# A change to a kernel

A Trainium2 kernel in raw Bass. Each change is traced through the code before it is run; then its result is given, and at the end why.

## The inputs

From the reference program:

~~~python
D_MODEL = 1024
BATCH = 1
SEQ = 256
DEPTH = 2
GRID_W = 64
CTX_LEN = 256
D_MIX = D_MODEL
HEAD_DIM = 64
CONV_CH = D_MIX // 4
CONV_K = 3
ATT_HEADS = D_MIX // 2 // HEAD_DIM
ATT_KV_HEADS = 2
ATT_GROUP = ATT_HEADS // ATT_KV_HEADS
WINDOW = 128
BLOCK = 128
GLA_HEADS = D_MIX // 4 // HEAD_DIM
GLA_DK = HEAD_DIM
GLA_DV = HEAD_DIM
GLA_RANK = 16
GLA_NORMALIZER = 16.0
GLA_CHUNK = 32
D_FF = ((8 * D_MODEL + 3 * 256 - 1) // (3 * 256)) * 256
N_MOD = 6
ROPE_BASE = 10000.0
EPS = 1e-6
COL_SIZES = (CONV_CH, CONV_CH, CONV_CH,
             ATT_HEADS * HEAD_DIM, ATT_KV_HEADS * HEAD_DIM, ATT_KV_HEADS * HEAD_DIM,
             GLA_HEADS * GLA_DK, GLA_HEADS * GLA_DK, GLA_HEADS * GLA_DV, GLA_HEADS * GLA_DV,
             2 * GLA_RANK)
N_IN = sum(COL_SIZES)
COL_SPLITS = tuple(int(v) for v in np.cumsum(COL_SIZES)[:-1])
N_MEM = 256
MLSTM_HEADS = 4
MLSTM_HEAD_DIM = D_MODEL // 16
MLSTM_WIDTH = MLSTM_HEADS * MLSTM_HEAD_DIM
MLSTM_CHUNK = 64
MLSTM_CONV = 4
def setup_inputs(seed=0):
    out = dict(first_inputs(seed))
    for name, value in second_inputs(seed + 1).items():
        if name != "x":
            out[name + "_2"] = value
    return out
def setup_inputs(seed=0):
    import zlib
    import numpy as np
    out = dict(_drawn_inputs(seed))
    spreads = {}
    factors = {'attn_sink': 3.886,
     'gla_norm_g': 3.989,
     'mlstm_b_i_2': 51.435,
     'conf_ln_b_2': 3.094,
     'norm_xattn_w_2': 3.54,
     'norm_final_w_2': 8.481,
     'mlstm_norm_w_2': 3.621}
    for name, (base, spread) in spreads.items():
        noise = np.random.default_rng([zlib.crc32(name.encode()), seed]).standard_normal(out[name].shape)
        drawn = base * np.exp(spread * noise) if base else spread * noise
        out[name] = __import__('jax').numpy.asarray(drawn.astype(out[name].dtype))
    for name, factor in factors.items():
        out[name] = (out[name] * factor).astype(out[name].dtype)
    return out
~~~

## The kernel

This version passes the check below. Parts that the changes do not touch are left out, as marked.

~~~python
from contextlib import ExitStack
import numpy as np
import concourse.bass as bass
from concourse import mybir
F32 = mybir.dt.float32
F32R = mybir.dt.float32r
U8 = mybir.dt.uint8
ALU = mybir.AluOpType
ACT = mybir.ActivationFunctionType
AX = mybir.AxisListType
P = 128
D = 1024
KT = D // P
T = 256
TT = T // P
EPS = 1e-6
DEPTH = 2
FF = 2816
FT = FF // P
HD = 64
N_EXP = 8
PIECE = 2048
SLOTS = 6
SPLITS = 3
AHEAD = 2
# ... lines 26 to 31 stand in the diff
               ln_w=2, ln_b=2, norm_x=8, norm_mem=8, norm_ffn=8)
def vector_columns():
    at, n = {}, 0
    for layer in range(DEPTH):
# ... lines 36 to 38 left out
    for layer in range(DEPTH):
# ... lines 40 to 46 left out
VEC, N_VEC = vector_columns()
# ... lines 48 to 53 left out
LEVELS = 7
N_FIRST = CONST["pair"][1]
WINDOWS = (MOD_PIECES, 2 * MOD_PIECES - EARLY - MOD_PIECES)
IN_SPLITS = 11
CONV_AT = 7
# ... lines 59 to 65 stand in the diff
def split_place(s):
    kinds = stream_kinds()
    at = [n for n, kind in enumerate(kinds) if kind == "split"]
    return at[s] if s < len(at) else s - len(at) + len(kinds)
def build(nc, A, y_out):
    with ExitStack() as ctx:
# ... lines 72 to 79 left out
        xT = sb("xT", [P, KT, 2 * T])
# ... lines 81 to 83 left out
        hT = sb("hT", [P, KT, 2 * T], over="h_lo")
        mixT = sb("mixT", [P, KT, 2 * T])
        mix_lo = sb("mix_lo", [P, KT, 2 * T], F32R, over="mixT")
        Z = sb("Z", [P, FT * 2 * T])
        Zr = sb("Zr", [P, FT * 2 * T], F32R, over="Z")
        tok = sb("tok", [P, 4 * 384])
        ring = sb("ring", [P, SLOTS, PIECE])
# ... lines 91 to 93 left out
        vec = sb("vec", [P, N_VEC])
        lvl_mask = sb("lvl_mask", [P, LEVELS, P], U8)
        gate_w = sb("gate_w", [64, DEPTH, 256])
        modT = sb("modT", [P, DEPTH, 48, 2])
        a1 = sb("a1", [P, DEPTH, 2, KT, 2])
        c_in = sb("c_in", [P, KT * 2])
        c_mat = sb("c_mat", [P, KT, 32])
# ... lines 101 to 106 left out
        bank = [psum[:, i, :] for i in range(8)]
# ... lines 108 to 110 left out
        def const(name, lo=0, hi=None):
            a, b = CONST[name]
            return cst[:, a + lo:(b if hi is None else a + hi)]
        def v(name, layer=0, lo=0, hi=None):
            a, b = VEC[name, layer]
            return vec[:, a + lo:(b if hi is None else a + hi)]
        sems, seen = {}, {}
        def sem(name):
            if name not in sems:
                sems[name] = ctx.enter_context(nc.semaphore(name))
            return sems[name]
        def await_next(e, name, n=1):
            k = seen[e.engine, name] = seen.get((e.engine, name), 0) + n
            e.wait_ge(sem(name), k)
# ... lines 125 to 128 left out
        def link(e, ins):
            name = f"own_{str(e.engine).split('.')[-1]}"
            ins.then_inc(sem(name), 1)
            await_next(e, name)
        def phase_end(e):
            me = {nc.tensor.engine: "pe", nc.scalar.engine: "act", nc.vector.engine: "dve"}[e.engine]
            e.drain().then_inc(sem(f"phase_{me}"), 1)
            for other in ("pe", "act", "dve"):
# ... lines 137 to 143 stand in the diff
            n, s = stream["n"], stream["s"]
            stream["n"] += 1
            stream["s"] += 1
            pe.wait_ge(sem("piece_split"), s + 1 + it * LOOP)
            return ring_hi[:, s % SPLITS, :], ring_lo[:, n % SLOTS, :]
        def whole_slot(pe):
            n = stream["n"]
            stream["n"] += 1
            pe.wait_ge(sem(f"piece_in_{n % SLOTS}"), 16 * (n // SLOTS + 1))
            return ring[:, n % SLOTS, :]
        def split_ahead(e, who, more=1, it=0, upto=None):
            wanted[who] = wanted.get(who, AHEAD) + more
            end = wanted[who] if upto is None else min(wanted[who], upto)
            for s in range(splits.get(who, 0), end):
                n = split_place(s)
                raw, hi, lo = ring[:, n % SLOTS, :], ring_hi[:, s % SPLITS, :], ring_lo[:, n % SLOTS, :]
                if who == "act":
                    e.wait_ge(sem(f"piece_in_{n % SLOTS}"), 16 * (n // SLOTS + 1) + it * (16 * LOOP // SLOTS))
                    if s >= SPLITS:
                        e.wait_ge(sem("piece_used"), split_place(s - SPLITS) + 1 + it * LOOP)
                    e.activation(hi, raw, ACT.Copy).then_inc(sem("piece_rounded"), 1)
                else:
                    e.wait_ge(sem("piece_rounded"), s + 1 + it * LOOP)
                    e.tensor_tensor(lo, raw, hi.bitcast(F32), ALU.subtract).then_inc(sem("piece_split"), 1)
            splits[who] = end
        def mm(pe, *args, last_of=None, **kw):
            ins = pe.matmul(*args, **kw)
            if last_of:
                ins.then_inc(sem(last_of), 1)
            elif stream["release"]:
                ins.then_inc(sem("piece_used"), 1)
                stream["release"] = False
            return ins
# ... lines 177 to 255 left out
        def copy(out, n, scale=1.0):
            return [("copy", out, scale, 0, n)]
        def feature_major(outs, a, b, scale=1.0, rows_=P):
# ... lines 259 to 264 left out
        def token_major(outs, first=0, lo=0, n=256, held="new"):
# ... lines 266 to 272 left out
            return res
        def pe_mean(pe, b, tiles, n0, n1, last_of="mean_square"):
# ... lines 275 to 281 stand in the diff
                   last_of=last_of if k == tiles[-1] else None)
            advance(pe, "squared", KT)
        def act_square(act, k, n0, n1, gains=None):
# ... lines 285 to 287 left out
            ins.then_inc(sem("squared"), 1)
        def act_squares(act, n0, n1):
            for k in range(KT):
                act_square(act, k, n0, n1)
        def dve_sum_squares(dve, k, n0, n1, last, gained=False):
            dve.wait_ge(sem("squared"), base(dve, "squared") + k + 1)
            ins = dve.tensor_tensor(hT[:, k, n0:n1], hT[:, k - 1, n0:n1], hT[:, k, n0:n1], ALU.add)
# ... lines 295 to 301 stand in the diff
            def step(act, g):
                if g == 0:
                    act.preload_act_table_set("natural_log")
# ... lines 305 to 315 left out
        def act_rms(act, b, n0, n1, tile=0):
            await_next(act, "mean_square")
            rs = mixT[:, tile, n0:n1]
            link(act, act.activation(rs, bank[b][:, n0:n1], ACT.Ln, bias=EPS))
            act.activation(rs, rs, ACT.Exp, scale=-0.5).then_inc(sem("inverse_rms"), 1)
        def act_apply_tile(act, segments, k):
            await_next(act, "normed")
            for a, b, gain, shift, rs in segments:
                hi, z = a_hi[:, k, a:b], hT[:, k, a:b]
                if shift is None:
                    ins = act.activation(hi, z, ACT.Copy)
                else:
                    ins = act.activation(hi, z, ACT.Identity, bias=shift(k))
            ins.then_inc(sem("h_rounded"), 1)
        def dve_norm_tile(dve, segments, k):
            for a, b, gain, shift, rs in segments:
                ins = dve.scalar_tensor_tensor(hT[:, k, a:b], xT[:, k, a:b], gain(k), rs, ALU.mult, ALU.mult)
            ins.then_inc(sem("normed"), 1)
        def dve_rest_tile(dve, segments, k, ready):
            await_next(dve, "h_rounded")
            for a, b, gain, shift, rs in segments:
                hi, lo, z = a_hi[:, k, a:b].bitcast(F32), h_lo[:, k, a:b], hT[:, k, a:b]
                if shift is None:
                    ins = dve.tensor_tensor(lo, z, hi, ALU.subtract)
                else:
                    ins = dve.scalar_tensor_tensor(lo, z, shift(k), hi, ALU.add, ALU.subtract)
            ins.then_inc(sem(ready), 1)
        def act_apply(act, segments):
            for k in range(KT):
                act_apply_tile(act, segments, k)
        def dve_apply(dve, segments):
            for k in range(KT):
                dve_norm_tile(dve, segments, k)
                if k:
                    dve_rest_tile(dve, segments, k - 1, "h_split")
            dve_rest_tile(dve, segments, KT - 1, "h_split")
# ... lines 352 to 356 left out
        def dve_later_half(dve, segment, first, ready="late_split"):
# ... lines 358 to 363 left out
        rs_last = hT[:, 0, T:2 * T]
        def pe_last_norm(pe, pre):
            for k in range(KT):
# ... lines 367 to 384 stand in the diff
                if k % 4 == 3:
                    ins.then_inc(sem("y_ready"), 1)
        def act_split_mix(act, tiles, n):
            for k in tiles:
                act.activation(a_hi[:, k, 0:n], mixT[:, k, 0:n], ACT.Copy).then_inc(sem("mix_rounded"), 1)
# ... lines 390 to 402 left out
        def up_parts(run, f):
            first = (4 if run == 1 else 0) + 2 * (f % 2)
# ... lines 405 to 567 left out
                        ins.then_inc(sem("turned"), 1)
# ... lines 569 to 612 left out
                        act.wait_ge(sem("turned"), td + 2 * j + e + 1)
# ... lines 614 to 638 left out
                            dve.wait_ge(sem("turned"), td + 2 * (i - BUF) + e + 1)
# ... lines 640 to 680 left out
                        pool.wait_ge(sem("turned"), td + 2 * (i - BUF) + e + 1)
# ... lines 682 to 709 left out
                  + ["act", "act"] + ["dve", "dve", "act", "dve"])
        in_outs = [0, 0]
# ... lines 712 to 745 stand in the diff
                lo = 8 + 24 * i
                if 2 * p <= lo < 2 * (p + n):
                    ins = dve.scalar_tensor_tensor(a1[:, layer, i, :, :], modT[:, layer, lo:lo + 8, :], 1.0,
                                                   v(name, layer).unsqueeze(2).to_broadcast([P, KT, 2]),
                                                   ALU.add, ALU.mult)
                    link(dve, ins)
        IN_HEADS = (range(EARLY, EARLY + 12), range(MOD_PIECES + EARLY, MOD_PIECES + EARLY + 4))
        IN_LEVELS = (range(IN_HEADS[0].stop, MOD_PIECES + EARLY), range(IN_HEADS[1].stop, 2 * MOD_PIECES))
        def pe_first(pe):
# ... lines 755 to 792 stand in the diff
                if i < n:
                    pe_mod_piece(pe, IN_HEADS[layer][i])
# ... lines 795 to 802 left out
        def b1_segment(layer, which, s, tile=0):
            return (s * T, (s + 1) * T, (lambda k: a1[:, layer, which, k, s:s + 1]),
                    (lambda k: modT[:, layer, 24 * which + k, s:s + 1]), mixT[:, tile, s * T:(s + 1) * T])
# ... lines 806 to 809 left out
        def pe_context_mean(pe):
            pe.wait_ge(sem("squared"), base(pe, "squared") + 5)
            pe_mean(pe, 4, (3, 4, 5, 6, 7), T, 2 * T)
# ... lines 813 to 817 left out
        def dve_x_norm(dve, f):
            if f == X_ROOT + 1:
                await_next(dve, "inverse_rms")
# ... lines 821 to 841 left out
        def act_in_steps(act, layer):
            def step(g):
                if g in (GATES_IN + 1, GATES_IN + 2):
                    act_log_sigmoid(act, Z[:, 1024 * (g - GATES_IN - 1):1024 * (g - GATES_IN)])
                if g == TURNS + 1:
                    await_next(act, "values_turned")
                    act.activation(tok[:, :].rearrange("p (t n) -> p t n", t=4)[:, :, 0:P],
                                   bank[7].rearrange("p (t n) -> p t n", t=4), ACT.Copy).then_inc(sem("values_taken"), 1)
                if g == DECAYS:
                    act_gla_decays(act)
                if g == DECAYS + 1:
                    act.preload_act_table_set("exp_and_others")
# ... lines 854 to 859 stand in the diff
                if g == GATES_IN - 1:
                    dve_gla_gates(dve)
# ... lines 862 to 974 left out
        def pe_gla_levels(pe, layer):
            tiles = range(4 if layer == 0 else 2)
            rd = base(pe, "gram_read")
            for t in tiles:
                if t == 3:
                    pe.wait_ge(sem("gram_read"), rd + 1)
                for h in range(4):
                    r = slice((h % 2) * HD, (h % 2 + 1) * HD)
                    mm(pe, gram(t, h), GK[r, h // 2, t * P:(t + 1) * P],
                       GQ[r, h // 2, t * P:(t + 1) * P], start=True, stop=True,
                       last_of="grams" if h == 3 else None)
            nt = len(tiles)
            pe_mod_columns(pe, IN_HEADS[layer])
            for l in range(LEVELS):
                await_next(pe, "level")
                for t in tiles:
# ... lines 991 to 994 left out
                    for h in range(4):
                        r = slice((h % 2) * HD, (h % 2 + 1) * HD)
                        at = slice(t * P, (t + 1) * P)
                        mm(pe, gram(t, h), keys_at[r, h // 2, at], queries_at[r, h // 2, at], start=True, stop=True,
                           last_of="grams" if h == 3 else None)
                if l and in_level(layer, l - 1):
                    pe_mod_columns(pe, in_level(layer, l - 1))
                for m in in_level(layer, l):
                    pe_mod_piece(pe, m)
            advance(pe, "gram_read", nt * (1 + LEVELS))
            pe.wait_ge(sem("gram_read"), base(pe, "gram_read"))
        HEAD_COLUMNS = (3, 3 + len(IN_LEVELS[0]) // 2 + 1)
        def act_gla_levels(act, layer):
            n = 2 * T if layer == 0 else T
            for l in range(LEVELS):
                for d in range(2):
                    await_next(act, "level_decay")
                    e = gE[d][:, :, 0:n]
                    act.activation(e, e, ACT.Exp).then_inc(sem("level_exp"), 1)
                for m in in_level(layer, l - 1) if l else ():
                    act_mod_rows(act, m)
                if l < 3:
                    if l == 0:
                        act.wait_ge(sem("mod_columns"), HEAD_COLUMNS[layer])
                    act_split_mix(act, (2 * l, 2 * l + 1), n)
                if l in (3, 4):
                    d = l - 3
                    act.activation(gQ[:, d, :, 0:n], gB[d][:, :, 0:n], ACT.Exp).then_inc(sem("query_exp"), 1)
# ... lines 1023 to 1189 left out
                act.activation(by_tile(gSq[:, c, :], n), gO[:, c, 0:n // P, :], ACT.Square).then_inc(sem("head_squared"), 1)
# ... lines 1191 to 1195 left out
                act.activation(gR[:, c, 0:n], gR[:, c, 0:n], ACT.Exp, scale=-0.5).then_inc(sem("head_rms"), 1)
# ... lines 1197 to 1199 left out
        def dve_gla_norm(dve, layer):
            n = 2 * T if layer == 0 else T
            for c in range(2):
                await_next(dve, "head_rms")
# ... lines 1204 to 1220 left out
        def out_groups_x_first():
            res = out_groups(range(KT), 2 * T, gate_gain(0, 0), 2)[0:6]
            for s in range(2):
                for d in (6, 7):
                    terms = [((lambda w, _, k=k, c=d % 2: w[:, k * 256 + c * P:k * 256 + (c + 1) * P]),
                              (lambda _, p, k=k, s=s: mix(p, k, s * T, (s + 1) * T))) for k in range(KT)]
                    evs = [("resid", xT[:, d, s * T:(s + 1) * T], gate_gain(0, 0)(d, s), 0, T)]
                    res.append((terms, P, T, evs, "new" if (s, d) == (0, 6) else "same"))
# ... lines 1229 to 1235 stand in the diff
                mm(pe, bank[5][:, 0:T], const("mean"), hT[:, k, 0:T], start=False, stop=k == 7,
                   last_of="mean_square" if k == 7 else None)
        def pe_context_last_mean(pe):
            sq = base(pe, "squared")
            for k in (5, 6, 7):
                if k > 5:
                    pe.wait_ge(sem("squared"), sq + k + 3)
                mm(pe, bank[5][:, T:2 * T], const("mean"), hT[:, k, T:2 * T], start=k == 5, stop=k == 7,
                   last_of="mean_square" if k == 7 else None)
# ... lines 1245 to 1262 left out
        def dve_x_first_norm(dve, rest):
            advance(dve, "squared", KT + 2)
            await_next(dve, "inverse_rms")
# ... lines 1266 to 1268 left out
                    dve_rest_tile(dve, [b1_segment(0, 1, 0)], k - 1, "h_split")
                if k == 2:
                    take_products(dve, "dve", rest, "dve", at=SPLIT_BANKS[1:])
            dve_rest_tile(dve, [b1_segment(0, 1, 0)], KT - 1, "h_split")
# ... lines 1273 to 1295 left out
        def rms2(c):
            return Zt[:, 12 + c, T:2 * T]
# ... lines 1298 to 1303 left out
        def z2(i):
            return Zt[:, i, 0:T]
# ... lines 1306 to 1330 left out
        def pe_mixer(pe, layer):
            def step(g):
                if g == CONV:
                    w = whole_slot(pe)
                    pe.wait_ge(sem("shifted"), 256 * (layer + 1))
                    for c in range(2):
                        for m in range(8):
                            for q in range(4):
                                at = ((c * 4 + q) * 8 + m) * 32
                                mm(pe, bank[5][32 * q:32 * q + 32, c * T:(c + 1) * T], w[:, at:at + 32],
                                   CPS[:, c, q, 4 * m:4 * m + T], start=m == 0, stop=m == 7,
                                   last_of="conv_sums" if m == 7 and q == 3 else None)
# ... lines 1343 to 1348 left out
                if g == MEANS:
                    await_next(pe, "conv_out", 2)
                    for c in range(2):
                        mm(pe, bank[6][:, 0:T], const("mean"), z2(6 + c), start=c == 0, stop=c == 1,
# ... lines 1353 to 1361 stand in the diff
                if g == GATES:
                    act_log_sigmoid(act, sc[:, 0:24].rearrange("p (t c) -> p t c", t=2))
                if g == CONV:
                    for c in range(2):
                        await_next(act, "conv_sums")
                        act.activation(z2(6 + c), bank[5][:, c * T:(c + 1) * T], ACT.Identity,
                                       bias=v("c_conv_b", layer, c, c + 1)).then_inc(sem("conv_out"), 1)
# ... lines 1369 to 1379 stand in the diff
                        act.activation(z2(c), z2(c), ACT.Silu)
                    for c in range(2):
# ... lines 1382 to 1387 left out
        def dve_mixer(dve, layer):
            z, t = SG[:, :, 4:16], sc[:, 0:24].rearrange("p (t c) -> p t c", t=2)
            def step(g):
# ... lines 1391 to 1433 left out
                if MEANS + 1 < g <= MEANS + 3:
                    dve_decay_columns(dve, 2 * (g - MEANS - 2))
# ... lines 1436 to 1442 stand in the diff
            return step
        def dve_decay_columns(dve, j):
# ... lines 1445 to 1499 left out
        def act_m_square(act, layer, c):
            act.wait_ge(sem("heads_out"), heads_before[layer] + 10 + 2 * c)
            act.activation(z2(8 + c), z2(6 + c), ACT.Square).then_inc(sem("head_squared"), 1)
        def pe_m_means(pe):
            for c in range(2):
                await_next(pe, "head_squared")
                mm(pe, bank[2 + c][:, 0:T], const("head_mean"), z2(8 + c), start=True, stop=True, last_of="head_mean_square")
        def act_m_norm(act, layer):
            act_m_square(act, layer, 1)
            act.preload_act_table_set("natural_log")
            await_next(act, "head_mean_square", 2)
            both = Zt[:, 12:14, T:2 * T]
            link(act, act.activation(both, psum[:, 2:4, 0:T], ACT.Ln, bias=EPS))
            act.activation(both, both, ACT.Exp, scale=-0.5).then_inc(sem("head_rms"), 1)
# ... lines 1514 to 1516 left out
        def dve_m_norm(dve, layer):
            await_next(dve, "head_rms")
            for c in range(2):
                link(dve, dve.scalar_tensor_tensor(z2(6 + c), z2(6 + c), v("m_norm", layer, c, c + 1), rms2(c),
                                                   ALU.mult, ALU.mult))
                dve.tensor_tensor(mixT[:, c, 0:T], z2(6 + c), z2(4 + c), ALU.mult).then_inc(sem("head_normed"), 1)
# ... lines 1523 to 1529 left out
        def pe_two_means(pe):
# ... lines 1531 to 1537 stand in the diff
            for k in (3, 4, 5, 6, 7):
                mm(pe, bank[7][:, 0:T], const("mean"), mixT[:, k, 0:T], start=k == 3, stop=k == 7,
                   last_of="two_means" if k == 7 else None)
# ... lines 1541 to 1548 left out
        X_BANKS, X_QUERIES, X_MEAN = (2, 3, 4, 5), (6, 4), 0
# ... lines 1550 to 1834 left out
        def release_now(pe):
            if stream["release"]:
                pe.drain().then_inc(sem("piece_used"), 1)
                stream["release"] = False
        rs_mem = c_mat[:, :, :].rearrange("p k s -> p (k s)")
# ... lines 1840 to 1844 left out
        def act_two_norms(act):
# ... lines 1846 to 1848 left out
            act.activation(rs_two, rs_two, ACT.Exp, scale=-0.5).then_inc(sem("inverse_rms"), 1)
# ... lines 1850 to 1855 left out
        def dve_first_normed(dve):
            for k in range(KT):
                dve.scalar_tensor_tensor(xT[:, k, 0:T], xT[:, k, 0:T], v("final1", 0, k, k + 1), rs_two[:, 0:T],
                                         ALU.mult, ALU.mult)
        MEM_SQUARES, MEM_ROOT, MEM_NORMED = 3, 13, 15
# ... lines 1861 to 1867 stand in the diff
            if MEM_SQUARES <= f < MEM_SQUARES + KT:
# ... lines 1869 to 1877 stand in the diff
            if 0 <= k < KT:
                await_next(dve, "mem_squared")
            if 0 < k < KT:
                ins = dve.tensor_tensor(hT[:, k, T:2 * T], hT[:, k - 1, T:2 * T], hT[:, k, T:2 * T], ALU.add)
                if k == KT - 1:
                    ins.then_inc(sem("mem_summed"), 1)
                else:
# ... lines 1885 to 1891 stand in the diff
            for k in tiles:
                act.wait_ge(sem("mem_normed"), k + 1)
                act.activation(a_hi[:, k, T:2 * T], xT[:, k, T:2 * T], ACT.Copy, scale=v("norm_mem", layer, k, k + 1))\
# ... lines 1895 to 1912 left out
        def _(sp):
            sp.dma_start(c_in[:, :], A["c"]).then_inc(sem("c_in"), 16)
            sp.dma_start(cst[:, 0:N_FIRST], A["constants"][:, 0:N_FIRST]).then_inc(sem("consts_in"), 16)
# ... lines 1916 to 1931 stand in the diff
            rounds = n_pieces // SLOTS
            with sp.Fori(2, rounds, 1) as r:
                for s in range(SLOTS):
                    sp.wait_ge(sem("piece_used"), (r - 1) * SLOTS + s + 1)
                    load(r * SLOTS + s, s)
            for s in range(n_pieces % SLOTS):
                sp.wait_ge(sem("piece_used"), (rounds - 1) * SLOTS + s + 1)
                load(rounds * SLOTS + s, s)
            sp.wait_ge(sem("phase_dve"), EXPERT_PHASES)
            with sp.If(sp.value_load(overflow[0:1, 0:1], min_val=0, max_val=1) > 0):
                again = N_EXP * FFN_PIECES
                with sp.Fori(0, again // SLOTS, 1) as r:
                    for s in range(SLOTS):
                        sp.wait_ge(sem("piece_used"), n_pieces + r * SLOTS + s - SLOTS + 1)
                        load(r * SLOTS + (n_pieces + s - again), (n_pieces + s) % SLOTS)
                sp.wait_ge(sem("y_ready"), 4)
            sp.nop()
            for half in range(2):
                sp.wait_ge(sem("y_ready"), half + 1)
                tiles = slice(4 * half, 4 * half + 4)
                sp.dma_start(y_out[:, tiles, :], hT[:, tiles, 0:T]).then_inc(sem("y_stored"), 16)
            sp.wait_ge(sem("y_stored"), 32)
        @block.tensor
        def _(pe):
            for layer in range(DEPTH):
                n = 2 * T if layer == 0 else T
                if layer == 0:
# ... lines 1959 to 1965 stand in the diff
                pe_gla_levels(pe, layer)
                pe_gla_out(pe, layer)
                if layer == 0:
                    pe_products(pe, out_groups_x_first(), "mix_split", "dve", at=SPLIT_BANKS,
                                inside=lambda k: pe_head_means(pe, 0) if k == 1 else None,
                                amid=lambda g, k: pe_x_first_mean(pe) if (g, k) == (8, 5) else None)
                    pe_ffn(pe, 0, between=lambda f: pe_context_step(pe, f))
                else:
                    pe_products(pe, out_groups(range(KT), n, gate_gain(layer, 0), 2), "mix_split", "dve", at=OUT_BANKS,
                                inside=lambda k: pe_head_means(pe, layer) if k == 1 else None)
# ... lines 1976 to 1979 left out
            for layer in range(DEPTH):
                if layer == 0:
                    pe_products(pe, key_groups(0, 0), "late_split", "act", at=FILL_BANKS,
                                inside=lambda k: pe_two_means(pe) if k == 3 else None)
# ... lines 1984 to 1986 left out
                pe_products(pe, b2_groups(layer), "h_split", B2_WHO, before=pe_mixer(pe, layer))
# ... lines 1988 to 1994 left out
                pe_products(pe, x_groups(layer), None, late=(X_QUERIES[layer], "h_split"), at=X_BANKS,
                            inside=lambda k: pe_mean(pe, X_MEAN, (5, 6, 7), 0, T) if k == 2 else None)
# ... lines 1997 to 2000 left out
                if layer == 0:
                    pe_products(pe, key_groups(1, 0), "late_split", "act", at=FILL_BANKS,
                                inside=lambda k: pe_mean(pe, 4, (5, 6, 7), 0, T) if k == 3 else None)
# ... lines 2004 to 2006 left out
                    pe_products(pe, router_groups(), "h_split")
# ... lines 2008 to 2017 left out
        def _(act):
            for layer in range(DEPTH):
# ... lines 2020 to 2026 stand in the diff
                later = act_later_half(act, b1_segment(1, 0, 1), 0) if layer else lambda g: None
                steps = act_in_steps(act, layer)
                take_products(act, "act", b1_groups(layer), B1_WHO, lambda g: (later(g), steps(g)), FIRST_SPLITS[layer])
# ... lines 2030 to 2100 left out
        def _(dve):
            for layer in range(DEPTH):
# ... lines 2103 to 2113 stand in the diff
                take_products(dve, "dve", b1_groups(layer), B1_WHO, lambda g: (later(g), steps(g)), FIRST_SPLITS[layer])
                phase_end(dve)
# ... lines 2116 to 2125 left out
                else:
# ... lines 2127 to 2129 left out
                    await_next(dve, "inverse_rms")
# ... lines 2131 to 2136 left out
            for layer in range(DEPTH):
                split_ahead(dve, "dve", 1)
                if layer == 0:
                    dve_two_norms(dve)
                    await_next(dve, "inverse_rms")
# ... lines 2142 to 2192 left out
            pool.dma_start(xT[:, :, T:2 * T], A["memT"]).then_inc(sem("mem_in"), 16)
# ... lines 2194 to 2221 left out
    after = np.where(r[None, :] >= r[:, None], 0.0, NEG)
# ... lines 2223 to 2239 left out
def by_columns(w, width=256):
    k, n = w.shape
    return w.reshape(k // P, P, n // width, width).transpose(2, 1, 0, 3).reshape(-1, P, PIECE)
# ... lines 2243 to 2263 left out
def kernel(**inputs):
    import concourse.bacc as bacc
# ... lines 2266 to 2272 stand in the diff
        none = np.zeros((D, 224), np.float32)
        w = np.concatenate([w[:, 0:768], w[:, 768:1280][:, heads], w[:, 2560:2576], none[:, 0:16], w[:, 2576:2592], none[:, 16:], w[:, 1280:2048], w[:, 2304:2560],
                            w[:, 2048:2304]], 1)
# ... lines 2276 to 2282 stand in the diff
            pieces += ffn_pieces(i["w_up"][l][:, 0:FF], i["w_up"][l][:, FF:2 * FF], i["w_down"][l])
    for l in range(DEPTH):
# ... lines 2285 to 2299 left out
    vec = np.zeros((P, N_VEC), np.float32)
# ... lines 2301 to 2327 left out
        gate_w[32 * d + 16] = i["gla_gate_b"][:, d]
    consts, level_masks = constants()
# ... lines 2330 to 2336 stand in the diff
    for name, a in arrays.items():
        A[name] = nc.dram_tensor(f"in_{name}", a.shape, mybir.dt.from_np(a.dtype), kind="ExternalInput").ap()
# ... lines 2339 to 2343 left out
~~~

## The check

Each version is built for the chip and then run in the instruction-level simulator with its race detector on. The run must end, and the outputs must be finite and agree with the reference within bounds. A version can fail by a data race, a semaphore race, a deadlock, NaN or inf, wrong values, a read of memory that it has not written, or a refusal by the build. The simulator fills memory that was never written with NaN and refuses most reads of bytes that still belong to an earlier tile.

## Change 1, to the kernel above

~~~diff
--- before.py
+++ after.py
@@ -26,6 +26,7 @@
 FFN_PIECES = FT + 2 * FT // 4
 MOD_PIECES = 6 * D // 256
 EARLY = 8
+IN_Z = 5
 NEG = -1.0e30
 B1_COLS = dict(b_mod=48, norm1=8, norm2=8, conv_w=6, sink=8, gla_g=1)
 B2_COLS = dict(norm_mix=8, m_conv_w=16, m_conv_b=4, gate_b=16, m_norm=2, c_conv_b=2,
@@ -59,7 +60,7 @@
 TAPS = 31
 FIRST_SPLITS = (IN_SPLITS, 2 * IN_SPLITS + 4 + 2 * FFN_PIECES)
 def stream_kinds():
-    return (["mod"] * EARLY + ["split"] * FIRST_SPLITS[0] + ["mod"] * WINDOWS[0]
+    return (["mod"] * (EARLY - IN_Z) + ["split"] * FIRST_SPLITS[0] + ["mod"] * WINDOWS[0]
             + ["split"] * (FIRST_SPLITS[1] - FIRST_SPLITS[0]) + ["mod"] * WINDOWS[1]
             + ["split"] * (4 + FFN_PIECES + 1 + CONV_AT) + ["conv"]
             + ["split"] * (13 - CONV_AT + 13 + FFN_PIECES + CONV_AT) + ["conv"])
@@ -137,7 +138,7 @@
                 if other != me:
                     await_next(e, f"phase_{other}")
         n_pieces = A["stream"].shape[0]
-        stream = {"n": 0, "s": 0, "release": False}
+        stream = {"n": EARLY - IN_Z, "s": 0, "release": False}
         splits, wanted = {}, {}
         LOOP = 2 * FFN_PIECES
         def piece_slot(pe, it=0):
@@ -275,7 +276,7 @@
             sq = base(pe, "squared")
             for k in tiles:
                 if k == tiles[0]:
-                    await_next(pe, "squares_summed")
+                    await_next(pe, "squares_by_dve")
                 else:
                     pe.wait_ge(sem("squared"), sq + k + 1)
                 mm(pe, bank[b][:, n0:n1], const("mean"), hT[:, k, n0:n1], start=k == tiles[0], stop=k == tiles[-1],
@@ -295,7 +296,7 @@
             if gained:
                 ins = dve.tensor_tensor(mixT[:, k, 0:T], mixT[:, k - 1, 0:T], mixT[:, k, 0:T], ALU.add)
             if last:
-                ins.then_inc(sem("squares_summed"), 1)
+                ins.then_inc(sem("squares_by_dve"), 1)
             else:
                 link(dve, ins)
         def act_square_residual(n):
@@ -367,18 +368,18 @@
                 if k % 2 == 0:
                     pe.wait_ge(sem("last_squared"), 4 * (pre == "o") + k // 2 + 1)
                 mm(pe, bank[2][:, 0:T], const("mean"), hT[:, k, 0:T], start=k == 0, stop=k == KT - 1,
-                   last_of="last_mean" if k == KT - 1 else None)
+                   last_of="mean_square" if k == KT - 1 else None)
         def act_last_norm(act, pre):
             act.preload_act_table_set("natural_log")
             for b in range(4):
                 act.wait_ge(sem(pre + "_x_added"), N_EXP * 4 + b + 1)
                 act.activation(hT[:, 2 * b:2 * b + 2, 0:T], xT[:, 2 * b:2 * b + 2, 0:T], ACT.Square)\
                    .then_inc(sem("last_squared"), 1)
-            act.wait_ge(sem("last_mean"), 1 + (pre == "o"))
+            await_next(act, "mean_square")
             link(act, act.activation(rs_last, bank[2][:, 0:T], ACT.Ln, bias=EPS))
-            act.activation(rs_last, rs_last, ACT.Exp, scale=-0.5).then_inc(sem("last_root"), 1)
+            act.activation(rs_last, rs_last, ACT.Exp, scale=-0.5).then_inc(sem("inverse_rms"), 1)
         def dve_last_norm(dve, pre):
-            dve.wait_ge(sem("last_root"), 1 + (pre == "o"))
+            await_next(dve, "inverse_rms")
             for k in range(KT):
                 ins = dve.scalar_tensor_tensor(hT[:, k, 0:T], xT[:, k, 0:T], v("final2", 0, k, k + 1), rs_last,
                                                ALU.mult, ALU.mult)
@@ -712,34 +713,45 @@
         lr_ones = Zt[0:64, 17, :]
         def lrT(d):
             return Zt[32 * d:32 * d + 16, 17, :]
+        def z_piece(m):
+            return Z[:, m * PIECE:(m + 1) * PIECE]
+        def rows_bank(m):
+            return bank[(5 if m < EARLY else 6) + m % 2][:, 0:256]
+        def column_sums(m, n=1):
+            return bank[4 + 3 * (m % 2) if m < EARLY else 7][:, 256 + 4 * m:256 + 4 * (m + n)]
         def pe_mod_piece(pe, m):
-            w = whole_slot(pe)
+            if m < IN_Z:
+                pe.wait_ge(sem(f"first_mod_{m}"), 16)
+            elif m < EARLY:
+                pe.wait_ge(sem(f"piece_in_{m - IN_Z}"), 16)
+            w = z_piece(m) if m < IN_Z else ring[:, m - IN_Z, :] if m < EARLY else whole_slot(pe)
             if m >= 2:
                 pe.wait_ge(sem("mod_rows"), m - 1)
             for k in range(KT):
                 q = slice(k % 4 * 32, k % 4 * 32 + 32)
-                mm(pe, bank[6 + m % 2][q, 0:256], c_mat[:, k, :], w[:, k * 256:(k + 1) * 256], start=k < 4, stop=k >= 4,
+                mm(pe, rows_bank(m)[q, :], c_mat[:, k, :], w[:, k * 256:(k + 1) * 256], start=k < 4, stop=k >= 4,
                    last_of="mod_sums" if k == KT - 1 else None)
-            stream["release"] = True
+            if m >= IN_Z:
+                stream["release"] = True
         rows_m = mixflat[:, 3072:4096].rearrange("p (m n) -> p m n", m=4)
         def mod_row(m):
-            for ms in (range(EARLY), *IN_HEADS):
+            for ms in IN_HEADS:
                 if m in ms:
                     return rows_a[:, m - ms.start, :]
             return rows_m[:, m % 4, :]
         def act_mod_rows(act, m):
             act.wait_ge(sem("mod_sums"), m + 1)
-            act.activation(mod_row(m), bank[6 + m % 2][:, 0:256], ACT.Copy).then_inc(sem("mod_rows"), 1)
+            act.activation(mod_row(m), rows_bank(m), ACT.Copy).then_inc(sem("mod_rows"), 1)
         def pe_mod_columns(pe, ms):
             pe.wait_ge(sem("mod_rows"), ms.stop)
             for m in ms:
                 for j in range(2):
-                    mm(pe, bank[7][:, 256 + 4 * m + 2 * j:258 + 4 * m + 2 * j], mod_row(m)[:, j * P:(j + 1) * P],
+                    mm(pe, column_sums(m)[:, 2 * j:2 * j + 2], mod_row(m)[:, j * P:(j + 1) * P],
                        const("pair"), start=True, stop=True, last_of="mod_columns" if m == ms.stop - 1 and j == 1 else None)
         def dve_mod_take(dve, first, n):
             layer, p = divmod(first, MOD_PIECES)
             link(dve, dve.tensor_tensor(modT[:, layer, 2 * p:2 * (p + n), :],
-                                        bank[7][:, 256 + 4 * first:256 + 4 * (first + n)].rearrange("p (j s) -> p j s", s=2),
+                                        column_sums(first, n).rearrange("p (j s) -> p j s", s=2),
                                         v("b_mod", layer, 2 * p, 2 * (p + n)).unsqueeze(2).to_broadcast([P, 2 * n, 2]),
                                         ALU.add))
             for i, name in ((0, "norm1"), (1, "norm2")):
@@ -755,38 +767,66 @@
             pe.wait_ge(sem("c_cleared"), 1)
             await_next(pe, "c_ready")
             pe.wait_ge(sem("consts_in"), 16)
-            for m in range(EARLY // 2):
-                pe_mod_piece(pe, m)
-            pe_mean(pe, 0, (KT - 1,), 0, 2 * T)
-            pe_mod_columns(pe, range(EARLY // 2))
-            for m in range(EARLY // 2, EARLY):
-                pe_mod_piece(pe, m)
-            pe_mod_columns(pe, range(EARLY // 2, EARLY))
+            for k in range(KT):
+                await_next(pe, "squared")
+                mm(pe, bank[0][:, 0:T], const("mean"), hT[:, k, 0:T], start=k == 0, stop=k == KT - 1)
+            for k in range(KT):
+                await_next(pe, "squares_by_dve")
+                mm(pe, bank[0][:, T:2 * T], const("mean"), hT[:, k, T:2 * T], start=k == 0, stop=k == KT - 1,
+                   last_of="mean_square" if k == KT - 1 else None)
+            pe_mod_piece(pe, 0)
+            pe_mod_piece(pe, 1)
+            pe_mod_columns(pe, range(0, 1))
+        def pe_first_step(pe, k):
+            if k + 2 < EARLY:
+                pe_mod_piece(pe, k + 2)
+            if k + 1 < EARLY:
+                pe_mod_columns(pe, range(k + 1, k + 2))
         def act_first(act):
             act.wait_ge(sem("c_in"), 16)
             act.wait_ge(sem("c_cleared"), 1)
             act.activation(c_mat[:, :, 0:2], c_in[:, :].rearrange("p (k s) -> p k s", s=2), ACT.Silu)\
                .then_inc(sem("c_ready"), 1)
+            act.preload_act_table_set("natural_log")
+            act.wait_ge(sem("x_in"), 16)
+            act_squares(act, 0, T)
+            split_ahead(act, "act", 0)
+            act_rms(act, 0, 0, 2 * T)
             act_mod_rows(act, 0)
             act_mod_rows(act, 1)
-            act.wait_ge(sem("x_in"), 32)
-            act_squares(act, 0, 2 * T)
-            for m in range(2, EARLY // 2):
-                act_mod_rows(act, m)
-            act_rms(act, 0, 0, 2 * T)
-            for m in range(EARLY // 2, EARLY):
-                act_mod_rows(act, m)
-            split_ahead(act, "act", 0)
+            for k in range(KT):
+                for s in range(2):
+                    act_apply_tile(act, [b1_segment(0, 0, s)], k)
+                if k + 2 < EARLY:
+                    act_mod_rows(act, k + 2)
+        def dve_first_take(dve, k):
+            link(dve, dve.tensor_tensor(modT[:, 0, 0:16, :].rearrange("p (u k) s -> p u k s", u=2)[:, :, k, :],
+                                        column_sums(k).rearrange("p (u s) -> p u s", s=2),
+                                        v("b_mod", 0, 0, 16).rearrange("p (u k) -> p u k", u=2)[:, :, k:k + 1]
+                                        .to_broadcast([P, 2, 2]), ALU.add))
+            link(dve, dve.scalar_tensor_tensor(a1[:, 0, 0, k, :], modT[:, 0, 8 + k, :], 1.0,
+                                               v("norm1", 0, k, k + 1).to_broadcast([P, 2]), ALU.add, ALU.mult))
         def dve_first(dve):
             dve.memset(c_mat[:, :, :], 0.0).then_inc(sem("c_cleared"), 1)
-            for k in range(1, KT):
-                dve_sum_squares(dve, k, 0, 2 * T, k == KT - 1)
+            dve.wait_ge(sem("context_in"), 16)
+            for k in range(KT):
+                x = xT[:, k, T:2 * T]
+                dve.tensor_tensor(hT[:, k, T:2 * T], x, x, ALU.mult).then_inc(sem("squares_by_dve"), 1)
             advance(dve, "squared", KT)
+            dve.wait_ge(sem("x_in"), 16)
             dve.wait_ge(sem("vectors_in"), 16)
-            await_next(dve, "mod_columns", 2)
-            dve_mod_take(dve, 0, EARLY)
-            dve.wait_ge(sem("x_in"), 32)
             split_ahead(dve, "dve", 0)
+            await_next(dve, "inverse_rms")
+            for k in range(KT):
+                await_next(dve, "mod_columns")
+                dve_first_take(dve, k)
+                for s in range(2):
+                    dve_norm_tile(dve, [b1_segment(0, 0, s)], k)
+                await_next(dve, "h_rounded")
+                dve_rest_tile(dve, [b1_segment(0, 0, 0), b1_segment(0, 0, 1)], k, "h_split")
+        def dve_level_masks(dve):
+            dve.wait_ge(sem("rest_in"), 48)
+            dve.tensor_copy(lvl_mask[:, :, :].rearrange("p l n -> p (l n)"), Z[:, 20 * 2 * T:20 * 2 * T + LEVELS * P])
         def pe_mod_heads(pe, layer):
             n = len(IN_HEADS[layer])
             def step(i):
@@ -854,6 +894,8 @@
             return step
         def dve_in_steps(dve, layer):
             def step(g):
+                if layer == 0 and g == 3:
+                    dve_level_masks(dve)
                 if g in (9, 11):
                     dve.wait_ge(sem("product_out_act"), in_outs[layer] + 3)
                     dve_conv(dve, layer, (g - 9) // 2)
@@ -1229,7 +1271,7 @@
             return res
         def pe_x_first_mean(pe):
             sq = base(pe, "squared")
-            await_next(pe, "squares_summed")
+            await_next(pe, "squares_by_dve")
             mm(pe, bank[5][:, 0:T], const("mean"), hT[:, 5, 0:T], start=True, stop=False)
             for k in (6, 7):
                 pe.wait_ge(sem("squared"), sq + k + 1)
@@ -1353,9 +1395,9 @@
                            last_of="ln_mean" if c == 1 else None)
                 if g == VARS:
                     for c in range(2):
-                        await_next(pe, "ln_squared")
+                        await_next(pe, "head_squared")
                         mm(pe, bank[7][:, 0:T], const("mean"), z2(8 + c), start=c == 0, stop=c == 1,
-                           last_of="ln_var" if c == 1 else None)
+                           last_of="head_mean_square" if c == 1 else None)
             return step
         def act_mixer(act, layer):
             def step(g):
@@ -1369,11 +1411,11 @@
                 if g == MEANS + 1:
                     for c in range(2):
                         await_next(act, "ln_centred")
-                        act.activation(z2(8 + c), z2(6 + c), ACT.Square).then_inc(sem("ln_squared"), 1)
+                        act.activation(z2(8 + c), z2(6 + c), ACT.Square).then_inc(sem("head_squared"), 1)
                 if g == VARS:
-                    await_next(act, "ln_var")
+                    await_next(act, "head_mean_square")
                     link(act, act.activation(rms2(0), bank[7][:, 0:T], ACT.Ln, bias=EPS, scale=4.0))
-                    act.activation(rms2(0), rms2(0), ACT.Exp, scale=-0.5).then_inc(sem("ln_rms"), 1)
+                    act.activation(rms2(0), rms2(0), ACT.Exp, scale=-0.5).then_inc(sem("head_rms"), 1)
                 if g == UNITS:
                     for c in range(4):
                         await_next(act, "m_conv")
@@ -1436,7 +1478,7 @@
                     dve_decay_columns(dve, 2 * (g - MEANS - 2) + 1)
                 if g == VARS + 2:
                     await_next(dve, "ln_centred", 2)
-                    await_next(dve, "ln_rms")
+                    await_next(dve, "head_rms")
                     for c in range(2):
                         dve.scalar_tensor_tensor(z2(6 + c), z2(6 + c), v("ln_w", layer, c, c + 1), rms2(0),
                                                  ALU.mult, ALU.mult).then_inc(sem("ln_scaled"), 1)
@@ -1531,7 +1573,7 @@
             sq = base(pe, "squared")
             for k in (3, 4, 5, 6, 7):
                 if k == 3:
-                    await_next(pe, "squares_summed")
+                    await_next(pe, "squares_by_dve")
                 else:
                     pe.wait_ge(sem("squared"), sq + k + 1)
                 mm(pe, bank[4][:, 0:T], const("mean"), hT[:, k, 0:T], start=k == 3, stop=k == 7)
@@ -1861,7 +1903,7 @@
         def pe_mem_mean(pe, f):
             if f == MEM_ROOT - 1:
                 pe.wait_ge(sem("mem_summed"), 1)
-                mm(pe, bank[4][:, 0:T], const("mean"), hT[:, KT - 1, T:2 * T], start=True, stop=True, last_of="mem_mean")
+                mm(pe, bank[4][:, 0:T], const("mean"), hT[:, KT - 1, T:2 * T], start=True, stop=True, last_of="mean_square")
         def act_mem_root(act, f):
             if f == MEM_SQUARES:
                 act.wait_ge(sem("mem_in"), 16)
@@ -1869,9 +1911,9 @@
                 k = f - MEM_SQUARES
                 act.activation(hT[:, k, T:2 * T], xT[:, k, T:2 * T], ACT.Square).then_inc(sem("mem_squared"), 1)
             if f == MEM_ROOT:
-                act.wait_ge(sem("mem_mean"), 1)
+                await_next(act, "mean_square")
                 link(act, act.activation(rs_mem, bank[4][:, 0:T], ACT.Ln, bias=EPS))
-                act.activation(rs_mem, rs_mem, ACT.Exp, scale=-0.5).then_inc(sem("mem_root"), 1)
+                act.activation(rs_mem, rs_mem, ACT.Exp, scale=-0.5).then_inc(sem("inverse_rms"), 1)
                 act.preload_act_table_set("silu_and_others")
         def dve_mem_norm(dve, f):
             k = f - MEM_SQUARES
@@ -1885,7 +1927,7 @@
                     link(dve, ins)
             k = f - MEM_NORMED
             if k == 0:
-                dve.wait_ge(sem("mem_root"), 1)
+                await_next(dve, "inverse_rms")
             for k in (2 * k, 2 * k + 1) if 0 <= k < KT // 2 else ():
                 dve.tensor_tensor(xT[:, k, T:2 * T], xT[:, k, T:2 * T], rs_mem, ALU.mult).then_inc(sem("mem_normed"), 1)
         def act_split_mem(act, layer, tiles):
@@ -1916,16 +1958,19 @@
             def load(n, s):
                 src = A["stream"][n] if isinstance(n, int) else A["stream"][bass.ds(n, 1)].rearrange("o p c -> (o p) c")
                 sp.dma_start(ring[:, s, :], src).then_inc(sem(f"piece_in_{s}"), 16)
-            for n in range(2 * SLOTS):
-                if n == 2:
-                    sp.dma_start(xT[:, :, 0:T], A["xT"]).then_inc(sem("x_in"), 16)
-                    sp.dma_start(xT[:, :, T:2 * T], A["ctxT"]).then_inc(sem("x_in"), 16)
-                if n == 4:
-                    sp.dma_start(vec[:, :], A["vectors"]).then_inc(sem("vectors_in"), 16)
-                if n >= SLOTS:
-                    sp.wait_ge(sem("piece_used"), n - SLOTS + 1)
+            sp.dma_start(xT[:, :, 0:T], A["xT"]).then_inc(sem("x_in"), 16)
+            sp.dma_start(xT[:, :, T:2 * T], A["ctxT"]).then_inc(sem("context_in"), 16)
+            sp.dma_start(vec[:, :], A["vectors"]).then_inc(sem("vectors_in"), 16)
+            for n in (3, 4):
+                load(n, n)
+            for m in range(IN_Z):
+                sp.dma_start(z_piece(m), A["first_mods"][m]).then_inc(sem(f"first_mod_{m}"), 16)
+            for n in (0, 1, 2, 5):
+                load(n, n)
+            for n in range(SLOTS, 2 * SLOTS):
+                sp.wait_ge(sem("piece_used"), n - SLOTS + 1)
                 load(n, n % SLOTS)
-                if n == EARLY + 2:
+                if n == SLOTS:
                     sp.dma_start(cst[:, N_FIRST:N_CONST], A["constants"][:, N_FIRST:N_CONST]).then_inc(sem("rest_in"), 16)
                     sp.dma_start(Z[:, 20 * 2 * T:20 * 2 * T + LEVELS * P], A["level_masks"]).then_inc(sem("rest_in"), 16)
                     sp.dma_start(gate_w[:, :, :], A["gate_w"]).then_inc(sem("rest_in"), 16)
@@ -1959,7 +2004,8 @@
                     pe_first(pe)
                 pe_products(pe, b1_groups(layer), "h_split", B1_WHO, late=(10, "late_split") if layer else None,
                             before=pe_in_steps(pe, layer),
-                            inside=lambda k: pe_context_mean(pe) if layer and k == 3 else None)
+                            inside=(lambda k: pe_context_mean(pe) if k == 3 else None) if layer
+                            else lambda k: pe_first_step(pe, k))
                 phase_end(pe)
                 pe_attention(pe, b1_pairs(layer), pe_mod_heads(pe, layer))
                 phase_end(pe)
@@ -2020,7 +2066,6 @@
                 n = 2 * T if layer == 0 else T
                 if layer == 0:
                     act_first(act)
-                    act_apply(act, [b1_segment(0, 0, 0), b1_segment(0, 0, 1)])
                 else:
                     act_rms(act, 4, T, 2 * T)
                 in_outs[layer] = base(act, "product_in_act")
@@ -2103,11 +2148,8 @@
                 n = 2 * T if layer == 0 else T
                 if layer == 0:
                     dve_first(dve)
-                await_next(dve, "inverse_rms")
-                if layer == 0:
-                    dve_apply(dve, [b1_segment(0, 0, 0), b1_segment(0, 0, 1)])
-                    dve.wait_ge(sem("rest_in"), 48)
-                    link(dve, dve.tensor_copy(lvl_mask[:, :, :].rearrange("p l n -> p (l n)"), Z[:, 20 * 2 * T:20 * 2 * T + LEVELS * P]))
+                else:
+                    await_next(dve, "inverse_rms")
                 dve.memset(lr_ones, 1.0)
                 later = dve_later_half(dve, b1_segment(1, 0, 1), 0) if layer else lambda g: None
                 steps = dve_in_steps(dve, layer)
@@ -2266,7 +2308,8 @@
     from concourse.bass_utils import run_bass_kernel_spmd
     i = {k: np.asarray(a) for k, a in inputs.items()}
     pieces = []
-    mods = np.concatenate([by_columns(i["w_mod"][l]) for l in range(DEPTH)], 0)
+    first = i["w_mod"][0][:, 0:2 * D].reshape(D, 2, KT, P).transpose(0, 2, 1, 3).reshape(D, 2 * D)
+    mods = np.concatenate([by_columns(first), by_columns(i["w_mod"][0][:, 2 * D:]), by_columns(i["w_mod"][1])], 0)
     heads = np.array([64 * h + k for t in range(4) for h in (t, t + 4) for k in range(64)])
     for l in range(DEPTH):
         w = i["w_in"][l]
@@ -2276,7 +2319,7 @@
         out = i["w_out"][l]
         out = np.concatenate([out[0:256], out[256:768][heads], out[768:]], 0)
         if l == 0:
-            pieces += [mods[0:EARLY], by_columns(w), mods[EARLY:EARLY + MOD_PIECES], by_columns(out)]
+            pieces += [mods[IN_Z:EARLY], by_columns(w), mods[EARLY:EARLY + MOD_PIECES], by_columns(out)]
         else:
             pieces += [by_columns(w), mods[EARLY + MOD_PIECES:], by_columns(out)]
         for _ in range(2 if l == 0 else 1):
@@ -2330,7 +2373,7 @@
     def turned(x):
         return np.ascontiguousarray(x.T.reshape(KT, P, T).transpose(1, 0, 2))
     arrays = dict(
-        stream=np.concatenate(pieces, 0), xT=turned(i["x"][0]), ctxT=turned(i["ctx"][0]), memT=turned(i["mem_2"][0]),
+        stream=np.concatenate(pieces, 0), first_mods=mods[0:IN_Z], xT=turned(i["x"][0]), ctxT=turned(i["ctx"][0]), memT=turned(i["mem_2"][0]),
         c=c_both, vectors=vec, constants=consts, level_masks=level_masks, gate_w=gate_w)
     nc = bacc.Bacc("TRN2", target_bir_lowering=False, num_devices=1)
     A = {}
~~~

### Trace

1. The hunks in order, facts only.
 - `IN_Z = 5`; `stream_kinds` starts with 3 mods instead of 8; PE's `stream["n"]` starts at 3.
 - `squares_summed` becomes `squares_by_dve` (`pe_mean`, sum of squares, x-first mean, two means). `last_mean`/`last_root` become `mean_square`/`inverse_rms`.
 - Mod pieces: m<5 come from Z, 5..7 from ring slots 0..2. Early rows use banks 5/6, early column sums banks 4/7. Early `mod_row` moves from `rows_a` to `rows_m`.
 - `pe_first`, `act_first`, `dve_first` are rewritten; `pe_first_step`, `dve_first_take`, `dve_level_masks` are new.
 - `ln_squared`/`ln_var`/`ln_rms` become the `head_*` names; `mem_mean`/`mem_root` take the shared names.
 - SP reorders its loads (`context_in`, `first_mod_m`). PE's b1 products call `pe_first_step` through `inside`. ACT and DVE lose the layer-0 `act_apply`/`dve_apply`.
 - Host: the first 2048 modulation columns are interleaved; `first_mods` is a new input.

2. Stream numbering. Does the consumed piece match the loaded one? The host gives `mods[5:8]`, then 11 w_in pieces, then `mods[8:32]`. Kinds are 3 mod, 11 split, 24 mod. Split 0 has place 3, and PE starts at n=3. After 11 splits n=14, where mod 8 stands. Splits 0 and 1 wait `piece_in_3`, `piece_in_4` at 16, which the two first loads supply. They agree.

3. `piece_used` order. Mod 5 at step 3 sets release. The next matmul is column 4 with j=0, which has no `last_of`, so it increments. Mods 6 and 7 do the same at steps 4 and 5, giving counts 1, 2, 3 before the first split piece finishes its k=7 matmuls. SP's load 6 waits for 1, and slot 0 is free then. The SP tail takes any `n_pieces` through `n_pieces % SLOTS`. The body of `pe_products` is left out; its earlier uses call `inside` once per k.

4. Does the k loop deadlock? `pe_first` emits mods 0 and 1 and column 0. DVE's k=0 needs `mod_columns` 1, and its two norms raise `normed` by 2. ACT's two applies raise `h_rounded` by 2; DVE consumes one directly and one in `dve_rest_tile`; then `h_split` is 1. Step 0 runs mod 2 (needs `mod_rows` 1) and column 1 (needs 2, already supplied). A middle trip, step 3: mod 5 needs `mod_rows` 4 and column 4 needs 5, which ACT gives after tile 2. Step 6 does column 7 only, needing 8; step 7 does nothing. Each tile needs only the column of the preceding step, so the chain advances.

5. Early PSUM. Rows m and m+2 share a bank; piece m+2 waits `mod_rows` at m+1, so row m has been read. Mod 7 and mod 8 both use bank 6, and mod 8 waits only for 7. Does it overwrite row 7? Column 7 earlier on PE waited for 8, which orders it. Columns k+1 and k-1 share a bank; DVE's read of k-1 precedes its `h_split`, which PE needs before step k's place in the loop. The second `start=True` in bank 0 clears bits rather than data, as the Trainium skill's PSUM page says, so the finished x half stays.

6. Row buffers. `rows_m[m % 4]` is rewritten by row m+4 after `mod_sums` m+5. Column m is issued on PE before that piece, and the Trainium skill's TensorE page states that matmuls complete in program order. Tiles 6 and 7 of mixT hold these rows and the root sits in tile 0, so they are disjoint.

7. Z. Pieces 0..4 fill columns 0..10239; level masks begin at 20·512 = 10240. `lr_ones` at 8704 overlaps piece 4, but DVE's memset follows eight `mod_columns` waits, by which mod 4 has been consumed. The later mask copy has `rest_in` at 48 in front of it, and `phase_end` drains it. Which b1 results enter Z tiles 20 and 21 before g=3 is left out.

8. Numbers. Piece k holds shift tile k then scale tile k; j=0 and j=1 give u=0 and u=1; `dve_first_take` writes modT[k] and modT[8+k], with matching biases, and a1 = (1+scale)·norm1. Shapes are [P,2,2] and [P,2]. `link` orders both writes before the norms. Correct.

9. Merged semaphores. `mean_square` and `head_mean_square` come from PE, `inverse_rms`, `head_squared` and `head_rms` from ACT, `squares_by_dve` from DVE. The relative waits follow program order where printed: two ln squares and one ln mean, then two head squares and two head means. The overflow norm is traced second. `squared` rises by 8 and is counted as 8 on PE and DVE. No fault is visible.

10. `mod_columns` changes its count. Each `pe_mod_columns` call increments once. Before, `pe_first` made two calls (0..3, 4..7), and DVE awaited 2. Now `pe_first` makes one and the steps seven: 8 in all. DVE's relative waits follow. Does any absolute wait remain? `HEAD_COLUMNS = (3, 3 + len(IN_LEVELS[0]) // 2 + 1)` and `act.wait_ge(sem("mod_columns"), HEAD_COLUMNS[layer])`, both untouched. Old counts: 2 early + 1 head call = 3 for layer 0. `IN_LEVELS[0]` is 20..31, 12 pieces in 6 pairs, so 3+6+1 = 10 for layer 1, exactly the old head call. New counts are 9 for layer 0's head call and 16 for layer 1's. The values 3 and 10 are now stale; 3 is reached in `pe_first_step(1)`, before attention.

11. What did that wait protect? After it ACT runs `act_split_mix(act, (0, 1), n)`, writing `a_hi[:, 0:2, 0:n]`. PE, in `pe_mod_columns(pe, IN_HEADS[layer])`, reads `rows_a[:, 0..11, :]`, 12·256 = 3072 columns. The definition of `rows_a` is left out. The wait has no other evident purpose: ACT does not read column sums there. The change itself moves early rows out of `rows_a` precisely where `act_apply_tile` now writes `a_hi` while rows are live. Both point to `rows_a` lying in a_hi.

12. Is there another order? ACT has only `level_decay` waits before the split in l=0. PE's head columns come after the first grams, and PE awaits `level` only after them. The last printed phase barrier precedes both. A DVE take of the head columns ahead of its first `level_decay` could order them, but that code is left out; the explicit wait suggests it is absent. Layer 1 has the same hole with 10 against 16.

13. Weighing. Streams, early rows, reordered weights and renamed semaphores all close. The stale `HEAD_COLUMNS` leaves ACT's write of a_hi unordered with PE's reads of the head modulation rows, first in layer 0's level 0. The race detector should report that before any wrong result reaches the outputs. The remaining doubt is the unseen location of `rows_a` and the unseen DVE level code. The forecast is a data race.

Verdict before the run: it fails with a data race (chance of passing: 8 in 100).

### Result

The version failed with a data race.

~~~text
RaceCondition: Single-core race (core 0)
READ(rows_a_68) without proper synchronization with prior op WRITE(h_parts_50) which is Activation instruction #165, but this READ is only synchronized with Activation instructions through #162.
Prior Instruction I-17590 : ACT Activation wait:S[mod_columns]>=3 out=[dt.float32r@h_parts_50_set:[[8192, 128], [1, 512]]] in=[dt.float32@mixT_52_set:[[4096, 128], [1, 512]], 0, 1, 0] func=ActivationFunctionType.Copy  update:S[mix_rounded]++1
Current Instruction I-1498 :  PE Matmult wait:S[mod_rows]>=20 out=[dt.float32@psum_set+3872:[[4096, 128], [1, 2]]] in=[dt.float32@cst_60_set+128:[[2562, 128], [1, 2]], dt.float32@rows_a_68_set:[[4096, 128], [1, 128]]] start_tensor_calc=True stop_tensor_calc=True tile_size=(128, 128) tile_position=(0, 0) 
~~~

## Trying a fix

Steps 10 to 12 found this fault: ACT Activation I-17590 writes `h_parts_50` at `S[mod_columns]>=3`, the stale layer-0 entry of `HEAD_COLUMNS`, while PE Matmult I-1498 (`S[mod_rows]>=20`) still reads `rows_a_68`. Both entries need eight early calls instead of two: 9 and 16.

~~~diff
--- before.py
+++ after.py
@@ -1046,5 +1046,5 @@
             advance(pe, "gram_read", nt * (1 + LEVELS))
             pe.wait_ge(sem("gram_read"), base(pe, "gram_read"))
-        HEAD_COLUMNS = (3, 3 + len(IN_LEVELS[0]) // 2 + 1)
+        HEAD_COLUMNS = (EARLY + 1, EARLY + 1 + len(IN_LEVELS[0]) // 2 + 1)
         def act_gla_levels(act, layer):
             n = 2 * T if layer == 0 else T
~~~

With `EARLY` at 8 the waits become 9 and 16, each reached only when the last head-column matmul of its layer completes, so ACT's split follows PE's reads. Too high a count would deadlock, but the old 3 and 10 map onto them exactly. PE needs nothing from the split before that call. A second fault may still hide in the left-out b1 writes over the level masks or in a merged semaphore; that is the smaller likelihood. Chance of passing: 85 in 100.

The patched version passed the check.

The run confirms that waits of 9 and 16 remove the reported race and let both layers finish with values in bounds; the patched version was not run on a chip. The patch cures the fault: it restores the old order for ACT's split and adds none beyond it. It gives up no part of the change. That layer 0's levels make six calls before layer 1's head call rests on the left-out `in_level` and on the old formula.

## Why change 1 failed

The deciding rule comes from the code: for `wait_ge` on `mod_columns` to hold ACT back until a layer's head columns are done, its count must be no lower than the number of increments up to and including that head call's own. Before the change, two early calls made 3 exactly that number, and this protected the rows. The Trainium skill's architecture page calls unsynchronized concurrent access to the same memory a real hazard, so a chip could load split activations in place of modulation rows; not run.

The trace in hindsight. The forecast of a data race was right, and by the real cause. Step 10 decided it, and its counts recount correctly; steps 11 and 12 hold as well.

Step 11 inferred that `rows_a` lies in `a_hi` because its definition is left out; the message settles that the buffers overlap. Step 12's doubt about an unseen DVE ordering is settled too: the message shows that nothing ordered ACT's write and PE's read. Steps 3, 5 and 7 rest partly on the left-out body of `pe_products` and on unseen writes to Z; the patched version leaves those lines unchanged and passes.

The layer 1 hole, 10 against 16, was not reached by the failing run; the patch removes it as well.

To carry over. When a change splits or adds calls that increment a shared semaphore, recount every absolute wait on that semaphore, including constants in untouched lines far from the change, and ask which buffer each wait protects, including one that is reached under another name.
